# A change to a kernel

A Trainium2 kernel in Tile. Each change is traced through the code before it is run; then its result is given, and at the end why.

## The inputs

From the reference program:

~~~python
D_MODEL = 1024
BATCH = 1
SEQ = 1024
DEPTH = 1
CHUNK = 64
N_META = 16
EPS = 1e-6
POOL_GROUPS = 4
POOL_WINDOWS = (2, 4, 8, 16)
POOL_WIDTH = D_MODEL // 4
POOL_GDIM = POOL_WIDTH // POOL_GROUPS
CONV_WIDTH = D_MODEL // 4
CONV_KSIZE = 31
FOX_HEADS = 8
FOX_HEAD_DIM = 64
FOX_WIDTH = FOX_HEADS * FOX_HEAD_DIM
Q_BLOCK = 128
N_BRANCH = 3
IN_SPLITS = (POOL_WIDTH, CONV_WIDTH, CONV_WIDTH, FOX_WIDTH, FOX_WIDTH, FOX_WIDTH, FOX_HEADS, N_BRANCH * D_MODEL)
N_IN = sum(IN_SPLITS)
N_GROUPS = 4
EXPERTS_PER_GROUP = 4
N_EXPERTS = N_GROUPS * EXPERTS_PER_GROUP
TOP_K = 2
EXPERT_HIDDEN = D_MODEL // 4
MAX_STREAM_OFFSET = 4096
D_RNN = D_MODEL
LRU_BLOCK_W = 256
LRU_BLOCKS = D_RNN // LRU_BLOCK_W
CONV_W = 4
LRU_C = 8.0
MLA_HEADS = 16
V_HEAD = D_MODEL // MLA_HEADS
QK_NOPE = 64
QK_ROPE = 32
QK_HEAD = QK_NOPE + QK_ROPE
Q_LORA = 768
KV_LORA = 256
ROPE_THETA = 10000.0
N_BRANCH_2 = 2
IN_SPLITS_2 = (D_RNN, D_RNN, Q_LORA, KV_LORA, QK_ROPE, N_BRANCH_2 * D_MODEL)
def setup_inputs(seed=0):
    out = dict(first_inputs(seed))
    for name, value in second_inputs(seed + 1).items():
        if name != "x":
            out[name + "_2"] = value
    return out
def setup_inputs(seed=0):
    import zlib
    import numpy as np
    out = dict(_drawn_inputs(seed))
    spreads = {}
    factors = {'router_g_b': 3.791,
     'router_e_b': 6.258,
     'lru_ba_2': 54.642,
     'lru_bx_2': 33.655,
     'q_a_g_2': 4.033,
     'kv_a_g_2': 3.708,
     'q_norm_g_2': 4.871,
     'k_norm_g_2': 4.809,
     'router_group_b_2': 17.303,
     'router_expert_b_2': 13.926}
    for name, (base, spread) in spreads.items():
        noise = np.random.default_rng([zlib.crc32(name.encode()), seed]).standard_normal(out[name].shape)
        drawn = base * np.exp(spread * noise) if base else spread * noise
        out[name] = __import__('jax').numpy.asarray(drawn.astype(out[name].dtype))
    for name, factor in factors.items():
        out[name] = (out[name] * factor).astype(out[name].dtype)
    return out
~~~

## The kernel

This version passes the check below. Parts that the changes do not touch are left out, as marked.

~~~python
from contextlib import ExitStack
import numpy as np
import concourse.bass as bass
import concourse.tile as tile
from concourse import mybir
from concourse._compat import with_exitstack
F32 = mybir.dt.float32
F32R = mybir.dt.float32r
BF = mybir.dt.bfloat16
I32 = mybir.dt.int32
AF = mybir.ActivationFunctionType
OP = mybir.AluOpType
# ... lines 13 to 15 left out
T = 1024
D = 1024
NM = 16
# ... lines 19 to 32 left out
class Side:
# ... lines 34 to 36 left out
    def add(self, tag, gen, after=-1):
        self.q.append((tag, gen, after))
    def step(self):
        tag, gen, _ = self.q[0]
        try:
            v = next(gen)
# ... lines 43 to 61 left out
class Lay:
    def __init__(self, NP, caps, order, small):
# ... lines 64 to 67 left out
        self.MS = self.most()
# ... lines 69 to 71 left out
    def most(self):
        best = 0
        for last in range(self.NP - 1, self.E):
            low = self.caps[last] + 1 if last >= self.NP else 0
            f = {0: 0}
            for p in range(last + 1):
                c, g = self.caps[p], {}
                least = low if p >= self.NP else 0
                for blocks in range(0, 9):
                    rows = max(least, c + 1 + 128 * (blocks - 1)) if blocks else least
                    if rows > T or (blocks == 0 and rows > c):
                        continue
                    for b, n in f.items():
                        k = b + blocks
                        if n + rows <= 2 * T and n + rows < g.get(k, 1 << 30):
                            g[k] = n + rows
# ... lines 88 to 90 left out
class Kern:
    def __init__(self, ctx, tc, A, out, dbg=None):
        self.ctx, self.tc, self.A, self.out, self.dbg_out = ctx, tc, A, out, dbg or {}
# ... lines 94 to 97 left out
        self.slab = ent(tc.tile_pool(name="slab", bufs=1))
# ... lines 99 to 107 left out
        return self.slab.tile([128, SLOT], dt, name="s4", tag="s4", bufs=42)
    def h(self, dt=F32):
        return self.slab.tile([128, 512], dt, name="s2", tag="s2", bufs=8)
# ... lines 111 to 116 left out
        return self.slab.tile([128, n], dt, name=f"{tag}{n}", tag=f"{tag}{n}", bufs=bufs)
# ... lines 118 to 161 left out
        ve, gp, A = self.ve, self.gp, self.A
# ... lines 163 to 214 left out
    def rstd_a(self, ss, n, width, rows=128):
        v, q = self.s(width)[:rows], self.s(width)[:rows]
# ... lines 217 to 228 left out
    def rstd(self, ss, n, width, rows=128):
        return self.rstd_b(*self.rstd_a(ss, n, width, rows))
# ... lines 231 to 266 left out
    def attn_max(self, H, half):
        qA, kA, KM, off = H["qA"], H["kA"], H["KM"], H["sh"]
        b1, b2 = (off + 384, off + 896) if off else (512, 1024)
        mx = self.MX[half][H["n"] % 2]
        for ii in range(4):
            i = 4 * half + ii
            end = off + 128 * (i + 1)
            ch = [(0, min(b1, end), 0)]
            if end > b1:
                ch.append((b1, min(b2, end), min(b1, end - 256)))
            if end > b2:
                ch.append((b2, end, end - 256))
# ... lines 279 to 307 left out
    def attn_stream(self, units, side, lag=2):
        pend, later = [], []
        def pv(it):
            H, U, half, j, rows, c, pf, first, last = it
# ... lines 312 to 314 left out
            self.mm(o[:66, c:], H["v"](j)[:rows], pf[:rows, c:], first, last and not c)
# ... lines 316 to 323 left out
        for u, (tag, geth, half) in enumerate(units):
            side.unit = u
            side.ensure(tag)
            H = geth()
# ... lines 328 to 330 left out
            U = {}
            for n, j in enumerate(order):
                diag = j >= 4 * half
                start = 128 * j - sh - q0
                rows = min(128, q0 + 512 + sh - 128 * j)
# ... lines 336 to 339 left out
                ksl = slice(128 * j, 128 * j + rows)
                qsl = slice(q0 + c, q0 + 512)
                for i, (k, q, K) in enumerate(H["P"]):
                    self.mm(s[:rows, c:], k[:K, ksl], q[:K, qsl], i == 0,
                            i == len(H["P"]) - 1 and not (diag and H["mT"] is not None))
                if diag and H["mT"] is not None:
                    e = min(start + 128, 512)
                    self.mm(s[:rows, c:e], self.idb[:rows, :rows], H["mT"][:rows, 128 + c - start:128 + e - start],
# ... lines 348 to 350 left out
                self.ac.activation(pf[:rows, c:], s[:rows, c:], AF.Exp)
                if diag and H["mT"] is None:
                    self.ac.activation(pf[64:128, start:start + 64], self.zb[64:128, 0:1].to_broadcast([64, 64]), AF.Copy)
                pend.append((H, U, half, j, rows, c, pf, n == 0, n == len(order) - 1))
# ... lines 355 to 368 left out
    def pair_stream(self, units, side, lag):
        pend, later, blk = [], [], 0
        def pv(it):
            Hs, U, half, j, rows, c, pf, first, last = it
# ... lines 373 to 375 left out
            for hh, H in enumerate(Hs):
                self.te.matmul(o[64 * hh:64 * hh + 64, c:], H["v"](j)[:rows], pf[:rows, hh, c:],
# ... lines 378 to 386 left out
        for u, (tag, geth, half) in enumerate(units):
# ... lines 388 to 390 left out
            H = Hs[0]
# ... lines 392 to 395 left out
            for n, j in enumerate(order):
                diag = j >= 4 * half
                start = 128 * j - sh - q0
                rows = min(128, q0 + 512 + sh - 128 * j)
                c = max(0, start)
                ext = 256 - (512 - c) if 64 < 512 - c < 256 else 0
                ksl = slice(128 * j, 128 * j + rows)
                qsl = slice(q0 + c - ext, q0 + 512)
                pf = self.t()[:, :1024].rearrange("p (h q) -> p h q", h=2)
                for hh, H in enumerate(Hs):
                    s = self.p()
                    for i, (k, q, K) in enumerate(H["P"]):
                        self.mm(s[:rows, c - ext:], k[:K, ksl], q[:K, qsl], i == 0,
                                i == len(H["P"]) - 1 and not (diag and H["mT"] is not None))
                    if diag and H["mT"] is not None:
                        e, z = min(start + 128, 512), c - ext
                        self.mm(s[:rows, z:e], self.idb[:rows, :rows], H["mT"][:rows, 128 + z - start:128 + e - start],
                                False, True)
                    self.ac.activation(pf[:rows, hh, c:], s[:rows, c:], AF.Exp)
# ... lines 415 to 422 left out
                elif n == 1:
                    U["acc"] = acc = self.t()[:, :1024].rearrange("p (h q) -> p h q", h=2)
                    eng.tensor_copy(acc[:, :, :c], prev[:, :, :c])
                    eng.tensor_tensor(acc[:rows, :, c:], prev[:rows, :, c:], pf[:rows, :, c:], op=OP.add)
                    prev = None
                else:
                    eng.tensor_tensor(acc[:rows, :, c:], acc[:rows, :, c:], pf[:rows, :, c:], op=OP.add)
                pend.append((Hs, U, half, j, rows, c, pf, n == 0, n == len(order) - 1))
# ... lines 431 to 465 left out
        A = self.A
# ... lines 467 to 501 left out
    def u_one(self):
        A, te, ac, ve = self.A, self.te, self.ac, self.ve
# ... lines 504 to 556 left out
        def rest():
            ss = self.s(4)
            for i in range(4):
                self.sumsq(xs[4 + i][:, :D], ss[:, i:i + 1])
                if i % 2:
                    yield
            r = self.rstd(ss, D, 4)
            for i in range(4):
                ve.tensor_scalar(xs[4 + i][:, :D], xs[4 + i][:, :D], r[:, i:i + 1], None, op0=OP.mult)
                if i % 2:
                    yield
            ps = self.p()
            for k in range(8):
                te.transpose(ps[:, k * NM:(k + 1) * NM], mt[:NM, k * 128:(k + 1) * 128], self.idn[:NM, :NM])
            for k in range(8):
                pk = ps[:, k * NM:(k + 1) * NM]
                ac.activation(self.uh[k][:, 0:NM], pk, AF.Copy, scale=g[:, k:k + 1])
                ve.scalar_tensor_tensor(self.ul[k][:, 0:NM], pk, g[:, k:k + 1], self.uh[k][:, 0:NM],
                                        op0=OP.mult, op1=OP.subtract)
            yield
            for k in range(8):
                ps = self.p()
                for i in range(4):
                    te.transpose(ps[:, i * 128:(i + 1) * 128], xs[4 + i][:, k * 128:(k + 1) * 128], self.idn)
                evac(k, ps, 1)
                if k % 4 == 3:
                    yield
        z = rest()
        for _ in v:
            next(z, None)
    def v_one(self):
        A, ve, ac = self.A, self.ve, self.ac
# ... lines 589 to 595 left out
        for grp, bs in ((0, (1, 2, 3)), (1, (1, 2, 3)), (0, (0,)), (1, (0,)), (0, (4, 5, 6, 7, 8)), (1, (4, 5, 6, 7, 8))):
            nc_, a = (264, 8) if grp == 0 else (256, 0)
            for b in bs:
                rows = 128 if b < 8 else NM
                cs = slice(b * 128, b * 128 + rows)
                p0 = self.p()
                for k in range(8):
# ... lines 603 to 605 left out
                    for u, w in ((uh, wh), (uh, wl), (ul, wh)):
                        f, e = k == 0 and u is uh and w is wh, k == 7 and u is ul
                        self.mm(p0[:rows, :nc_], u, w[:, o:o + nc_], f, e)
                o = (b % 2) * 528 + grp * 264
                hv = V[b // 2][:rows, o:o + 264].rearrange("p (h c) -> p h c", h=4)
                pv = p0[:rows, a:a + 256].rearrange("p (h c) -> p h c", h=4)
                ac.activation(hv[:, :, 0:64], pv, AF.Copy)
                self.gp.tensor_copy(hv[:, :, 64:66], self.one16[:rows, 0:4, :])
                if grp == 0:
                    ve.tensor_add(fg[:rows, b, :], p0[:rows, 0:8], bf[:rows, :])
# ... lines 616 to 619 left out
    def forget(self):
# ... lines 621 to 635 left out
        for b in range(9):
            rows = 128 if b < 8 else NM
            ps = self.p()
            self.te.transpose(ps[:8, :rows], lfv[:rows, b, :], self.idn[:rows, :rows])
            c0 = b * 128
            ac.activation(fr[:8, c0:c0 + rows], ps[:8, :rows], AF.Copy, scale=-1.0)
        F = self.t()
        on = self.t()
# ... lines 644 to 683 left out
        for _ in range(2):
# ... lines 685 to 703 left out
    def prep_one(self, KQ, SE, h, half, Hs):
# ... lines 705 to 707 left out
        if half == 0:
            qA, qB, kA, kB = SE[h % 2]
            H = Hs[h] = dict(n=h, qA=qA, qS=qB, kA=kA, kS=kB, KM=66, KF=67, sh=NM, ad=AD1, mQ=self.mQ1, mT=self.mT1,
# ... lines 711 to 716 left out
        H = Hs[h]
# ... lines 718 to 731 left out
    def make_ys(self):
        self.ys = {}
        z = self.t()
        self.ve.memset(z, 0.0)
        for lay in self.lays:
            ys = self.ys[lay.E] = self.d([lay.RB + lay.MS * 128, D], F32, f"ys{lay.E}")
            for b in range(lay.MS):
                if b % 3 == 0:
                    yield
                self.sy.dma_start(ys[lay.RB + b * 128:lay.RB + (b + 1) * 128, :], z[:, :D])
    def attn_one(self):
# ... lines 743 to 761 left out
        for pr in range(4):
            if pr == 2:
                self.LD, self.LS = 1, 1
                SE[0] = self.sets(64, 67)
                for half in range(2):
                    for _ in prep(0, half):
                        pass
# ... lines 769 to 783 left out
    def attn_units(self, heads, prep, Hs, done):
# ... lines 785 to 791 left out
        for n, h in enumerate(heads):
            def geth(h=h, end=n == len(heads) - 1):
                H = Hs[h]
# ... lines 795 to 809 left out
    def pair_units(self, pairs, prep, Hs, done):
# ... lines 811 to 816 left out
        def ready(n, hs):
            late = []
            def go(x):
# ... lines 820 to 824 left out
                late.append([PUT, *x[1:]])
                return max(v, 0)
            for half in range(2):
                for g, tag in [(prep(h, half), None) for h in hs] + [
                        (mx(h, half), (n, half) if h % 2 else None) for h in hs]:
                    for v in g:
                        if v < 0:
                            late.append([PUT, g, tag])
                            break
                        yield v
                        for x in late:
                            x[0] -= 1
                        if late and late[0][0] <= 0:
                            v = go(late.pop(0))
                            if v:
                                yield v
            while late:
                yield -1
                go(late.pop(0))
# ... lines 844 to 859 left out
        A, ac, ve = self.A, self.ac, self.ve
# ... lines 861 to 893 left out
        A, ac, ve, cw = self.A, self.ac, self.ve, self.cw
# ... lines 895 to 943 left out
        A, ac, ve = self.A, self.ac, self.ve
# ... lines 945 to 982 left out
    def merge_one(self):
# ... lines 984 to 991 left out
        def branch(W, o, ys, nk, g, first, m):
            pa, pb = self.ytile(W, o, ys, nk)
# ... lines 994 to 1017 left out
        for _ in zero:
            pass
# ... lines 1020 to 1033 left out
    def ytile(self, W, o, ys, nk):
        wh, wl = W
        pa, pb = self.p(), self.p()
        for k in range(nk):
            ks = slice(o + k * 128, o + k * 128 + 128)
            for w, j in ((wh, 0), (wh, 1), (wl, 0)):
                f, e = k == 0 and w is wh and j == 0, k == nk - 1 and w is wl
                self.mm(pa, w[:, ks], ys[k][j][:, 0:512], f, e)
                self.mm(pb, w[:, ks], ys[k][j][:, 512:1024], f, e)
# ... lines 1043 to 1065 left out
    def mix_out(self, resid, g_ffn, lay, tag, kept=None):
        ac, ve, te = self.ac, self.ve, self.te
        E = lay.E
# ... lines 1069 to 1072 left out
        vs = self.d([T, D], F32, "vs" + tag)
# ... lines 1074 to 1079 left out
        def router(todo):
            vs = []
            for i, h, r in todo:
# ... lines 1083 to 1089 left out
                vs.append(vT)
            yield
            ps = self.p()
            n = len(vs) * 128
            for j, vT in enumerate(vs):
# ... lines 1095 to 1097 left out
            vs = vT = None
# ... lines 1099 to 1143 left out
        rest = []
        def evac(i, p0, p1):
# ... lines 1146 to 1172 left out
            self.gp.dma_start(vs[rs, :], v[:, :D])
# ... lines 1174 to 1178 left out
        for i in range(G, 8):
# ... lines 1180 to 1184 left out
            for k in range(8):
# ... lines 1186 to 1190 left out
                if i == 7 and k == 3:
                    ch = self.choose(L, lay, 4, 7, R_)
# ... lines 1193 to 1204 left out
            if i == 4:
                R_ = self.route_new(lay)
# ... lines 1207 to 1210 left out
            if i == 5:
                ch = self.choose(L, lay, 0, 4, R_)
# ... lines 1213 to 1219 left out
        for _ in todo:
            pass
        c7 = self.choose(L, lay, 7, 8, R_)
        next(ev)
        next(c7)
        self.LS, self.LD = 0, 6 * lay.NP - 1
# ... lines 1226 to 1231 left out
        return vs, self.route(L, lay, R_, tag)
    def choose(self, L, lay, t0, t1, R):
        ac, ve, te = self.ac, self.ve, self.te
        W = 192
        E, n = lay.E, t1 - t0
        EG = E // 4
        arena, at = self.t(), [0]
# ... lines 1239 to 1272 left out
            ve.tensor_tensor(R["A"][:, k, ts, :].rearrange("p t (g j) -> p t g j", g=4),
                             ohg[:, :, :, None].to_broadcast([128, n, 4, EG]),
                             ohs[k][:, :, None, :].to_broadcast([128, n, 4, EG]), op=OP.mult)
# ... lines 1276 to 1284 left out
        bt = self.slab.tile([128, 2 * SLOT], BF, name="s4", tag="s4", bufs=42)
# ... lines 1286 to 1294 left out
            ve.tensor_tensor(C2[:, k, :, 1, :], R["A"][:, k, ts, :], bc(self.tid[:, ts], E), op=OP.mult)
# ... lines 1296 to 1302 left out
    def route_new(self, lay):
        E, sm, ve, gp = lay.E, self.slab, self.ve, self.gp
# ... lines 1305 to 1325 left out
        for src, dst in ((self.io[:, :E], R["kb"]), (pm, R["kc"])):
            gp.tensor_scalar(dst, src, float(-lay.NP), -131072.0, op0=OP.add, op1=OP.mult)
# ... lines 1328 to 1330 left out
        while p < E:
            q = p
            while q < E and lay.caps[q] == lay.caps[p]:
                q += 1
            gp.memset(R["cap"][:, p:q], float(lay.caps[p]))
            gp.tensor_scalar(R["base"][:, p:q], self.io[:, p:q], float(-p), float(lay.caps[p]),
                             op0=OP.add, op1=OP.mult)
            gp.tensor_scalar(R["base"][:, p:q], R["base"][:, p:q], float(lay.base[p]), None, op0=OP.add)
            p = q
        return R
    def route(self, L, lay, R, tag):
        ve, te = self.ve, self.te
        E, W, sm = lay.E, 192, self.slab
# ... lines 1344 to 1367 left out
        r = dict(lay=lay, idx=idx)
        R["ix"] = None
        r["gen"] = self.route_rest(L, lay, R, tag, r, tr, ar, bt)
        return r
    def route_rest(self, L, lay, R, tag, r, tr, ar, bt):
        ac, ve, te, gp = self.ac, self.ve, self.te, self.gp
        E, MS, RB = lay.E, lay.MS, lay.RB
# ... lines 1375 to 1394 left out
        for _ in range(4):
# ... lines 1396 to 1402 left out
        for _ in range(4):
# ... lines 1404 to 1408 left out
        at = self.t()
# ... lines 1410 to 1433 left out
        slot = sm.tile([128, 16], I32, name="slot", tag="slot", bufs=1)
        ve.tensor_copy(slot, sl)
        nr = sm.tile([128, 1], I32, name="nr", tag="nr", bufs=1)
        ve.tensor_copy(nr, tab[:, 3, E - 1:E])
        yield
        ve.tensor_scalar(sl, sl, float(-RB), None, op0=OP.add)
        floor(sl, 128, lb)
        ve.scalar_tensor_tensor(sl, lb, -128.0, sl, op0=OP.mult, op1=OP.add)
        yield
        C1 = self.t()[:, :16 * MS].rearrange("p (a b) -> p a b", b=MS)
        C2 = self.t(BF)[:, :32 * MS].rearrange("p (a c b) -> p a c b", c=2, b=MS)
        ve.tensor_tensor(C1, self.io[:, None, :MS].to_broadcast([128, 16, MS]),
                         lb[:, :, None].to_broadcast([128, 16, MS]), op=OP.is_equal)
        ac.activation(C2[:, :, 0, :], C1, AF.Copy, scale=self.pcol[:, 0:1])
        ve.tensor_tensor(C2[:, :, 1, :], C1, self.tid[:, :, None].to_broadcast([128, 16, MS]), op=OP.mult)
        C1 = None
        yield
        R1 = self.slab.tile([128, 2 * SLOT], BF, name="s4", tag="s4", bufs=42)[:, :2048]
        R1 = R1.rearrange("p (a b) -> p a b", b=128)
        for h in range(2):
            ve.tensor_tensor(R1[:, 8 * h:8 * h + 8], self.io[:, None, :128].to_broadcast([128, 8, 128]),
                             sl[:, h * 8:h * 8 + 8, None].to_broadcast([128, 8, 128]), op=OP.is_equal)
            yield
        for _ in range(4):
            yield
        ps = self.p()
        for a in range(16):
            te.matmul(ps[:, :2 * MS], R1[:, a, :], C2[:, a].rearrange("p c b -> p (c b)"), start=a == 0, stop=a == 15)
        C2 = R1 = None
        ixf = mk(MS)
        ve.tensor_copy(ixf, ps[:, :MS])
        ve.scalar_tensor_tensor(ixf, ps[:, MS:2 * MS], 128.0, ixf, op0=OP.mult, op1=OP.add)
        lix = sm.tile([128, MS], I32, name="lix", tag="lix", bufs=1)
        ve.tensor_copy(lix, ixf)
        ps = None
        yield
        cw = sm.tile([128, 16], F32, name="cw", tag="cw", bufs=1)
        dg = mk(32).rearrange("p (t g) -> p t g", g=4)
        ve.tensor_tensor(dg, L[:, :, 0:4], R["gm"][:, :, None].to_broadcast([128, 8, 4]), op=OP.subtract)
        ac.activation(dg, dg, AF.Exp)
        pg, d, q = (mk(8) for j in range(3))
        ve.tensor_reduce(pg, dg, axis=AX.X, op=OP.add)
        ve.reciprocal(pg, pg)
        ve.tensor_sub(d, R["m2"], R["m1"])
        ac.activation(d, d, AF.Exp)
        ve.tensor_scalar(q, d, 1.0, None, op0=OP.add)
        ve.reciprocal(q, q)
        ve.tensor_mul(cw[:, 0:8], pg, q)
        ve.tensor_mul(cw[:, 8:16], cw[:, 0:8], d)
        yield
        cmp = self.t()[:, :MS * E].rearrange("p (a b) -> p a b", b=E)
        ve.tensor_tensor(cmp, tab[:, 3, None, :].to_broadcast([128, MS, E]),
                         self.io[:, :MS, None].to_broadcast([128, MS, E]), op=OP.is_le)
        ei, p4 = mk(MS), mk(1)
        ve.tensor_reduce(ei, cmp, axis=AX.X, op=OP.add)
        ve.tensor_scalar(ei, ei, float(E - 1), None, op0=OP.min)
        yield
        wf = mk(6 * MS).rearrange("p (m c) -> p m c", c=6)
        ve.tensor_scalar(p4, self.pcol, 4.0, None, op0=OP.mult)
        for kk in range(6):
            ve.tensor_scalar(wf[:, :, kk], ei, 512.0 if kk < 4 else 256.0, float(kk) if kk < 4 else 128.0 * (kk - 4),
                             op0=OP.mult, op1=OP.add)
        ve.tensor_scalar(wf[:, :, 0:4], wf[:, :, 0:4], p4, None, op0=OP.add)
        ve.tensor_scalar(wf[:, :, 4:6], wf[:, :, 4:6], self.pcol, None, op0=OP.add)
        wi = sm.tile([128, MS, 6], I32, name="wi" + tag, tag="wi" + tag, bufs=1)
        ve.tensor_copy(wi, wf)
        r.update(slot=slot, nr=nr, lix=lix, cw=cw, wi=wi)
    def plan_moe(self, w1, w3, w2, lay, box):
        a1 = w1.rearrange("e (p kk k) h -> e kk p (k h)", kk=4, k=2)
        a3 = w3.rearrange("e (p kk k) h -> e kk p (k h)", kk=4, k=2)
        a2 = w2.rearrange("e (k p) d -> e k p d", k=2)
        lo, hi, al = (lambda t: t[:, 0:512]), (lambda t: t[:, 512:1024]), (lambda t: t[:, 0:1024])
        val = {}
        def src(a, p, k):
            if p < lay.NP:
                return a[p, k]
            def go(dst):
                if p not in val:
                    val.clear()
                    val[p] = self.nc.values_load(
                        box["r"]["idx"][0:1, 2, p:p + 1], engines=[mybir.EngineType.SP], min_val=0, max_val=lay.E - 1)
                self.sy.dma_start(dst, a[bass.ds(val[p], 1), k].rearrange("o p f -> (o p) f"))
            return go
        for p in lay.order:
            for kk in range(4):
# ... lines 1519 to 1525 stand in the diff
        ys = self.ys[lay.E]
        X, Hn, HT, XG, WK = {}, {}, {}, {}, {}
        def gather(b):
            XG[b] = []
            for j, (s, n) in enumerate(lay.units(b)):
                x = self.t()
                gp.indirect_dma_start(out=x[:n, :D], out_offset=None, in_=vs,
                                      in_offset=bass.IndirectOffsetOnAxis(ap=r["idx"][:n, j, b:b + 1], axis=0))
                XG[b].append((x[:n], self.idn[:n, :n], s, n))
        def xT(b):
            X[b] = []
            for x, idn, s, n in XG.pop(b):
                if n <= small:
                    xx = self.t(F32R)[:, :16 * n].rearrange("p (k j n) -> p k j n", k=8, j=2)
                    ps = self.p()
                    for k in range(8):
                        te.transpose(ps[:, k * n:(k + 1) * n], x[:, k * 128:(k + 1) * 128], idn)
                    pv = ps[:, :8 * n].rearrange("p (k n) -> p k n", k=8)
                    ac.activation(xx[:, :, 0, :], pv, AF.Copy)
                    ve.tensor_sub(xx[:, :, 1, :], pv, xx[:, :, 0, :])
                    X[b].append((xx, None, s, n))
                    continue
                xh, xl = self.t(F32R), self.t(F32R)
                m = 512 // n
                for q in range(0, 8, m):
                    ps, w = self.p(), min(m, 8 - q) * n
                    for k in range(q, min(q + m, 8)):
                        te.transpose(ps[:, (k - q) * n:(k - q + 1) * n], x[:, k * 128:(k + 1) * 128], idn)
                    sl = slice(q * n, q * n + w)
                    ac.activation(xh[:, sl], ps[:, :w], AF.Copy)
                    ve.tensor_sub(xl[:, sl], ps[:, :w], xh[:, sl])
                X[b].append((xh, xl, s, n))
        def up(b):
            U = X.pop(b)
            P = [self.p() for _ in U]
            for kk in range(4):
                wh, wl = self.w()
                next(gen, None)
                for k in range(2):
                    for ps, (xh, xl, s, n) in zip(P, U):
                        c = 2 * kk + k
                        if xl is None:
                            ops = [(xh[:, c].rearrange("p j n -> p (j n)"), w) for w in (wh, wl)]
                        else:
                            ops = [(x[:, c * n:(c + 1) * n], w) for x, w in ((xh, wh), (xh, wl), (xl, wh))]
                        m = 2 * n if xl is None else n
                        for j, (x, w) in enumerate(ops):
                            rhs = w[:, :1024].rearrange("p (w k h) -> p w k h", w=2, k=2)[:, :, k, :]
                            te.matmul(ps[:m].rearrange("p (w h) -> p w h", w=2), x, rhs,
                                      start=c == 0 and j == 0, stop=c == 7 and j == len(ops) - 1)
            Hn[b] = []
            for ps, (_, xl, s, n) in zip(P, U):
                h = self.h()
                if xl is None:
                    ac.activation(h[:n], ps[n:2 * n], AF.Copy)
                    ve.tensor_add(h[:n], ps[:n], h[:n])
                    ac.activation(h[:n, 0:256], h[:n, 0:256], AF.Silu)
                    ve.tensor_mul(h[:n, 256:512], h[:n, 0:256], h[:n, 256:512])
                else:
                    ac.activation(h[:n, 0:256], ps[:n, 0:256], AF.Silu)
                    ve.tensor_mul(h[:n, 256:512], h[:n, 0:256], ps[:n, 256:512])
                Hn[b].append((h, s, n))
        def hT(b):
            HT[b] = []
            for h, s, n in Hn.pop(b):
                ps = self.p()
                for k in range(2):
                    te.transpose(ps[:, k * n:(k + 1) * n], h[:n, 256 + k * 128:256 + (k + 1) * 128], self.idn[:n, :n])
                t = self.h(F32R)
                tv = t.rearrange("p (k j n) -> p k j n", k=2, j=2)[:, :, :, :n]
                if n <= small:
                    tv = t[:, :4 * n].rearrange("p (k j n) -> p k j n", k=2, j=2)
                pv = ps[:, 0:2 * n].rearrange("p (k n) -> p k n", k=2)
                ac.activation(tv[:, :, 0, :], pv, AF.Copy)
                ve.tensor_sub(tv[:, :, 1, :], pv, tv[:, :, 0, :])
                t = tv
                HT[b].append((t, s, n))
        def down(b):
            W = WK.pop(b)
            for t, s, n in HT.pop(b):
                p0, p1 = self.p(), self.p()
                for k in range(2):
                    wh, wl = W[k]
                    if n <= small:
                        m, ops = 2 * n, [(t[:, k].rearrange("p j n -> p (j n)"), w) for w in (wh, wl)]
                    else:
                        hh, hl = t[:, k, 0, :], t[:, k, 1, :]
                        m, ops = n, ((hh, wh), (hh, wl), (hl, wh))
                    for j, (a, w) in enumerate(ops):
                        f, e = k == 0 and j == 0, k == 1 and j == len(ops) - 1
                        self.mm(p0[:m], a, w[:, 0:512], f, e)
                        self.mm(p1[:m], a, w[:, 512:1024], f, e)
                y = self.t()
                for ps, o in ((p0, 0), (p1, 512)):
                    if n <= small:
                        ac.activation(y[:n, o:o + 512], ps[n:2 * n], AF.Copy)
                        ve.tensor_add(y[:n, o:o + 512], ps[:n], y[:n, o:o + 512])
                    else:
                        ac.activation(y[:n, o:o + 512], ps[:n], AF.Copy)
                gp.dma_start(ys[s:s + n, :], y[:n, :D])
        O = lay.order
        gen = r.pop("gen")
        gather(O[0])
        gather(O[1])
        self.LS = MLP
        self.w_ahead()
        self.LS, self.LD = MLS, MLD[lay.E]
        xT(O[0])
        for i, b in enumerate(O):
            if i + 2 < len(O):
                gather(O[i + 2])
            if i + 1 < len(O):
                xT(O[i + 1])
            if i:
                hT(O[i - 1])
            if i == len(O) - 1:
                self.LS, self.LD = 2, 4
# ... lines 1643 to 1648 stand in the diff
                down(O[i - 1])
        hT(O[-1])
        down(O[-1])
        return ys
    def moe_rest(self, r, vs, ys, w1, w3, w2):
        ac, ve, te, gp = self.ac, self.ve, self.te, self.gp
        lay = r["lay"]
        g1 = w1.rearrange("e (p kk k) h -> (e p kk) (k h)", kk=4, k=2)
        g3 = w3.rearrange("e (p kk k) h -> (e p kk) (k h)", kk=4, k=2)
        g2 = w2.rearrange("e r d -> (e r) d")
        def gather(dst, src, ix):
            gp.indirect_dma_start(out=dst, out_offset=None, in_=src,
                                  in_offset=bass.IndirectOffsetOnAxis(ap=ix, axis=0))
        n = r["n"]
        with self.tc.For_i(0, n, 1) as i:
            ix, wx = self.s(1, I32, tag="lx", bufs=1), self.s(6, I32, tag="lw", bufs=1)
            ve.tensor_copy(ix, r["lix"][:, bass.ds(i, 1)])
            ve.tensor_copy(wx, r["wi"][:, bass.ds(i, 1), :].rearrange("p o c -> p (o c)"))
            x = self.t()
            gather(x[:, :D], vs, ix[:, 0:1])
            xh, xl = self.t(F32R), self.t(F32R)
            for q in range(2):
                ps = self.p()
                for k in range(4):
                    kk = 4 * q + k
                    te.transpose(ps[:, k * 128:(k + 1) * 128], x[:, kk * 128:(kk + 1) * 128], self.idn)
                self.split(ps, xh[:, q * 512:q * 512 + 512], xl[:, q * 512:q * 512 + 512])
            ps = self.p()
            for kk in range(4):
                st, wh, wl = self.t(), self.t(F32R), self.t(F32R)
                gather(st[:, 0:512], g1, wx[:, kk:kk + 1])
                gather(st[:, 512:1024], g3, wx[:, kk:kk + 1])
                self.split(st[:, :D], wh[:, :D], wl[:, :D])
                for k in range(2):
                    ks = slice((2 * kk + k) * 128, (2 * kk + k) * 128 + 128)
                    for a, w in ((xh, wh), (xh, wl), (xl, wh)):
                        te.matmul(ps.rearrange("p (w h) -> p w h", w=2), a[:, ks],
                                  w[:, :1024].rearrange("p (w k h) -> p w k h", w=2, k=2)[:, :, k, :],
                                  start=kk == 0 and k == 0 and a is xh and w is wh,
                                  stop=kk == 3 and k == 1 and a is xl)
            h = self.h()
            ac.activation(h[:, 0:256], ps[:, 0:256], AF.Silu)
            ve.tensor_mul(h[:, 256:512], h[:, 0:256], ps[:, 256:512])
            ps = self.p()
            for k in range(2):
                te.transpose(ps[:, k * 128:(k + 1) * 128], h[:, 256 + k * 128:256 + (k + 1) * 128], self.idn)
            t = self.h(F32R)
            self.split(ps[:, 0:256], t[:, 0:256], t[:, 256:512])
            p0, p1 = self.p(), self.p()
            for k in range(2):
                st, wh, wl = self.t(), self.t(F32R), self.t(F32R)
                gather(st[:, :D], g2, wx[:, 4 + k:5 + k])
                self.split(st[:, :D], wh[:, :D], wl[:, :D])
                hh, hl = t[:, k * 128:k * 128 + 128], t[:, 256 + k * 128:256 + k * 128 + 128]
                for a, w in ((hh, wh), (hh, wl), (hl, wh)):
                    f, e = k == 0 and a is hh and w is wh, k == 1 and a is hl
                    self.mm(p0, a, w[:, 0:512], f, e)
                    self.mm(p1, a, w[:, 512:1024], f, e)
            y = self.t()
            ac.activation(y[:, 0:512], p0, AF.Copy)
            ve.tensor_copy(y[:, 512:1024], p1)
            self.sy.dma_start(ys[bass.ds(i * 128 + lay.RB, 128), :], y[:, :D])
    def fetch(self, i, r, ys):
        t = []
        for k in range(2):
            y = self.t()
            self.gp.indirect_dma_start(out=y[:, :D], out_offset=None, in_=ys,
                                       in_offset=bass.IndirectOffsetOnAxis(
                                           ap=r["slot"][:, 8 * k + i:8 * k + i + 1], axis=0))
            t.append(y)
        return t
    def combine(self, i, r, t):
        h = self.hk[i]
        for k in range(2):
            self.ve.scalar_tensor_tensor(h[:, :D], t[k][:, :D], r["cw"][:, 8 * k + i:8 * k + i + 1], h[:, :D],
                                         op0=OP.mult, op1=OP.add)
        return h
    def plan_two(self):
        A = self.A
        wk = A["w_in_2"][0].rearrange("(k p) c -> p k c", p=128)
# ... lines 1729 to 1763 left out
    def join(self, r, ys):
        A, ve, ac, te = self.A, self.ve, self.ac, self.te
# ... lines 1766 to 1768 left out
        for i in range(AH):
            F[i] = self.fetch(i, r, ys)
# ... lines 1771 to 1782 left out
        late = []
        def flush():
            while late:
                sumsq(*late.pop(0))
        def first():
            for i in range(8):
# ... lines 1789 to 1795 left out
                late.append((h[:, :D], ss[:, c:c + 1]))
# ... lines 1797 to 1800 left out
                late.append((y0[:, :D], ss[:, 2 + c:3 + c]))
                X[i] = y0
                h = y0 = y1 = None
                if i + AH < 8:
                    F[i + AH] = self.fetch(i + AH, r, ys)
# ... lines 1806 to 1877 left out
        for _ in range(6):
# ... lines 1879 to 1913 left out
        A, ac, ve = self.A, self.ac, self.ve
# ... lines 1915 to 2039 left out
        A, ac, ve, lt = self.A, self.ac, self.ve, self.lt
# ... lines 2041 to 2087 left out
        A, ac, ve = self.A, self.ac, self.ve
# ... lines 2089 to 2196 left out
    def q_kv(self):
# ... lines 2198 to 2202 left out
        pend, at = [], []
# ... lines 2204 to 2311 left out
        for ip, _ in enumerate(query(0)):
# ... lines 2313 to 2316 left out
        for _ in stage1(0, self.w(), S, early):
            pass
        b = stage2(0, S)
        for _ in query(1):
# ... lines 2321 to 2354 left out
        def rest(h0=h0, k=stage2(3, prev)):
            yield from h0
            yield from k
        a = b = h0 = None
        self.kv_last = rest()
# ... lines 2360 to 2367 left out
    def prep_two(self, RW, SE, h, half, Hs):
        ac, ve = self.ac, self.ve
        pr, hh = divmod(h, 2)
        if half == 0:
            qA, qB, kA, kB = SE[h % 4]
            H = Hs[h] = dict(n=h, qA=qA, qB=qB, kA=kA, kB=kB, KM=96, KF=97, sh=0, ad=AD2, mQ=None, mT=None,
                             P=((kA, qA, 97), (kA, qB, 96), (kB, qA, 96)))
            def v(j, o=66 * h):
                return self.v2[j][:, o:o + 64]
            H["v"] = v
        H = Hs[h]
        sl = slice(half * 512, half * 512 + 512)
        raw = RW[(pr, half)]
        for src, a, b in ((raw[0], "kA", "kB"), (raw[1], "qA", "qB")):
            ps = self.p()
            for i in range(4):
                o = i * 192 + hh * 96
                self.te.transpose(ps[:96, i * 128:(i + 1) * 128], src[:, o:o + 96], self.idn)
            if a == "kA":
                ve.tensor_copy(H[a][:96, sl], ps[:96])
                ve.tensor_sub(H[b][:96, sl], ps[:96], H[a][:96, sl])
            else:
                ac.activation(H[a][:96, sl], ps[:96], AF.Copy, scale=self.qcol[:96])
                ve.scalar_tensor_tensor(H[b][:96, sl], ps[:96], self.qcol[:96], H[a][:96, sl],
                                        op0=OP.mult, op1=OP.subtract)
            yield 550
        raw = None
        if hh:
            del RW[(pr, half)]
            if pr < 7:
                self.raw_two(RW, pr + 1, half)
    def attn_two(self):
        ve, gp = self.ve, self.gp
        self.ms = self.d([8, 128, T], F32, "ms")
        Y, (Hs, RW, SE), RL = {}, self.a2, self.RL2
        self.a2 = self.RL2 = None
        def done(half, pv, acc, c):
            if half == 0:
                Y[c] = (self.t(), [])
            y, accs = Y[c]
            self.ac.activation(y[:, half * 512:half * 512 + 512], pv, AF.Copy)
            accs.append(acc)
            if not half:
                if c == 7:
                    self.mix_ahead(range(6))
                return ()
            Y.pop(c)
            ya, g1 = self.t(), self.t()
            self.sy.dma_start(ya[:, :T], self.yas[c])
            self.sy.dma_start(g1[:, :T], self.g1s[c])
            def fin():
                self.attn_norm(y, RL[c % 2][1], y)
                if c == 0:
                    self.dbg("yb2", y[:, :T])
                ve.tensor_tensor(y[:, :T], y[:, :T], g1[:, :T], op=OP.mult)
                gp.tensor_tensor(y[:, :T], y[:, :T], ya[:, :T], op=OP.add)
                gp.dma_start(self.ms[c], y[:, :T])
            return self.attn_tail(accs, RL[c % 2], fin)
        self.pair_units(8, lambda h, half: self.prep_two(RW, SE, h, half, Hs), Hs, done)
        self.v2 = None
    def run(self):
        A = self.A
        l1, l2 = self.lays = (
            Lay(2, [192] * 9 + [128] * 7, [0, 1, 9, 2, 10, 3, 4, 11, 5, 12, 6, 13, 7, 14, 8, 15], 64),
            Lay(3, [128] * 3 + [192] + [128] * 3 + [96] * 4 + [80] * 6 + [64] * 10 + [48] * 5, list(range(32)), 0))
        b1, b2 = {}, {}
        self.plan_one()
        self.plan_moe(A["exp_w1"][0], A["exp_w3"][0], A["exp_w2"][0], l1, b1)
        self.plan_two()
        self.plan_moe(A["w_gate_2"][0], A["w_up_2"][0], A["w_down_2"][0], l2, b2)
        self.consts()
        self.u_one()
        self.dbg("uT0", self.uh[0].bitcast(F32)[:, NM:NM + T])
        self.attn_one()
        self.LD, self.LS = 3, 1
        self.dbg("yc0", self.ycs[0])
        self.conv_pool_in()
        self.mix_load(A["router_g"][0], A["router_e"][0], A["router_g_b"][0], A["router_e_b"][0],
                      A["norm2_g"][0], 16)
        self.merge_one()
        self.uh = self.ul = None
# ... lines 2449 to 2456 stand in the diff
        self.LD, self.LS = 2, 2
        self.latents()
        self.LD, self.LS = 5, 3
        self.mix_load(A["router_group_w_2"][0], A["router_expert_w_2"][0], A["router_group_b_2"][0],
                      A["router_expert_b_2"][0], A["norm_ffn_g_2"][0], 32)
        self.q_kv()
        self.attn_two()
        kept = self.d([T, D], F32, "kept")
        vs, b2["r"] = self.mix_out(self.x2, A["norm_ffn_g_2"][0], l2, "2", kept)
        def rows():
# ... lines 2467 to 2474 stand in the diff
            self.sy.dma_start(self.out[0][i * 128:(i + 1) * 128, :], h[:, :D])
            if i + 6 < 8:
                F[i + 6] = self.fetch(i + 6, b2["r"], ys)
@with_exitstack
def tile_two_blocks(ctx, tc, args, out, dbg=None):
    Kern(ctx, tc, args, out, dbg).run()
_INS = ["x", "meta", "norm1_g", "w_in", "b_forget", "pool_w", "pool_b", "pool_scale", "conv_w", "conv_b",
        "conv_ln_g", "conv_ln_b", "w_out_a", "w_out_b", "w_out_c", "w_o", "norm2_g", "router_g", "router_g_b",
        "router_e", "router_e_b", "exp_w1", "exp_w3", "exp_w2", "final_g", "positions_2", "norm_mix_g_2", "w_in_2",
        "conv_w_2", "conv_b_2", "lru_wa_2", "lru_ba_2", "lru_wx_2", "lru_bx_2", "lru_lambda_2", "q_a_g_2", "w_uq_2",
        "kv_a_g_2", "w_ukv_2", "q_norm_g_2", "k_norm_g_2", "w_out_2", "norm_ffn_g_2", "router_group_w_2",
        "router_group_b_2", "router_expert_w_2", "router_expert_b_2", "w_gate_2", "w_up_2", "w_down_2"]
def kernel(**inputs):
    import concourse.bacc as _bacc
    from concourse.bass_utils import run_bass_kernel_spmd as _run
    nc = _bacc.Bacc("TRN2", target_bir_lowering=False, num_devices=1)
    arrays, args = {}, {}
    for name in _INS:
        a = np.ascontiguousarray(inputs[name])
        arrays[f"in_{name}"] = a
        args[name] = nc.dram_tensor(f"in_{name}", a.shape, mybir.dt.from_np(a.dtype), kind="ExternalInput").ap()
    out = nc.dram_tensor("out_0", (1, T, D), F32, kind="ExternalOutput").ap()
    with tile.TileContext(nc) as tc:
        tile_two_blocks(tc, args, out)
    r = _run(nc, [arrays], core_ids=[0])
    return r.results[0]["out_0"]
~~~

## The check

Each version is built for the chip and then run in the instruction-level simulator with its race detector on. The run must end, and the outputs must be finite and agree with the reference within bounds. A version can fail by a data race, a semaphore race, a deadlock, NaN or inf, wrong values, a read of memory that it has not written, or a refusal by the build. The simulator fills memory that was never written with NaN and refuses most reads of bytes that still belong to an earlier tile. Tile gives a tile its slot at its first write; tiles of one tag take their slots in the order in which the code first writes them, while other ready work may be reordered; a deadlock over slots is found when the kernel is built.

## Change 1, to the kernel above

~~~diff
--- before.py
+++ after.py
@@ -1519,7 +1519,7 @@
                 self.w_add([(lo, src(a1, p, kk)), (hi, src(a3, p, kk))], 1024)
             for k2 in range(2):
                 self.w_add([(al, src(a2, p, k2))], 1024, k2 == 1)
-    def moe(self, r, vs, late=None):
+    def moe(self, r, vs, late, rest):
         ac, ve, te, gp = self.ac, self.ve, self.te, self.gp
         lay = r["lay"]
         small = lay.small
@@ -1643,6 +1643,9 @@
                 if late:
                     late()
                 r["n"] = self.nc.values_load(r["nr"][0:1, 0:1], min_val=0, max_val=lay.MS)
+                for _ in gen:
+                    pass
+                rest(r, ys)
             up(b)
             WK[b] = [self.w() for _ in range(2)]
             if i:
@@ -2449,8 +2452,8 @@
         vs, b1["r"] = self.mix_out(A["x"][0], A["norm2_g"][0], l1, "1")
         def gains():
             self.fg = (self.bcast(A["final_g"], D, self.t()), self.col(A["norm_mix_g_2"][0], 8))
-        ys = self.moe(b1["r"], vs, gains)
-        self.moe_rest(b1["r"], vs, ys, A["exp_w1"][0], A["exp_w3"][0], A["exp_w2"][0])
+        ys = self.moe(b1["r"], vs, gains, lambda r, ys: self.moe_rest(
+            r, vs, ys, A["exp_w1"][0], A["exp_w3"][0], A["exp_w2"][0]))
         self.LS, self.LD = 1, 3
         self.join(b1["r"], ys)
         self.lru()
@@ -2467,8 +2470,8 @@
             self.hk = [self.t() for _ in range(8)]
             for i, h in enumerate(self.hk):
                 self.sy.dma_start(h[:, :D], kept[i * 128:(i + 1) * 128, :])
-        ys = self.moe(b2["r"], vs, rows)
-        self.moe_rest(b2["r"], vs, ys, A["w_gate_2"][0], A["w_up_2"][0], A["w_down_2"][0])
+        ys = self.moe(b2["r"], vs, rows, lambda r, ys: self.moe_rest(
+            r, vs, ys, A["w_gate_2"][0], A["w_up_2"][0], A["w_down_2"][0]))
         F = {i: self.fetch(i, b2["r"], ys) for i in range(6)}
         for i in range(8):
             h = self.combine(i, b2["r"], F.pop(i))
~~~

### Trace

**Step 1. The hunks.**
- Hunk 1: the signature becomes `def moe(self, r, vs, late, rest)`. It touches no buffer.
- Hunk 2: in the branch `if i == len(O) - 1`, after `r["n"]` is loaded, `gen` is drained and `rest(r, ys)` is called. The whole `For_i` of `moe_rest` now stands before the last `up(b)`. Touched: tags `s4` (42 slots) and `s2` (8 slots), the PSUM tiles of `self.p()`, the small tiles `lx` and `lw`, and rows of `ys` from `lay.RB`.
- Hunks 3 and 4: both callers pass a lambda around `moe_rest` and drop the later call.

**Step 2. Names and arguments.** Both calls give four arguments: `self.moe(b1["r"], vs, gains, lambda r, ys: ...)` and the same with `rows`. Inside `moe`, `ys = self.ys[lay.E]` and `gen = r.pop("gen")` are assigned before the loop over `O`. The lambda reads `vs` from `run` when it is called. For layer 1 that happens inside the first `moe`, before `vs, b2["r"] = ...` rebinds the name. Each layer gathers from its own `vs`, and its weights are named explicitly.

**Step 3. Is the routing data ready at the new place?** `moe_rest` reads `r["n"]`, `r["lix"]` and `r["wi"]`. The last two appear only in `r.update(slot=slot, nr=nr, lix=lix, cw=cw, wi=wi)`, the last line of `route_rest`. The line before the drain already reads `r["nr"]`, a key from that same update, so the generator must have ended by then: each `up` steps it four times, giving 60 steps over 15 blocks in layer 1 and 124 over 31 in layer 2. The new drain therefore does nothing. `r["n"]` is set before the call, with `max_val=lay.MS`.

**Step 4. The loop's rows against the rows still to be written.** After the loop, `down(O[-2])` and `down(O[-1])` run `gp.dma_start(ys[s:s + n, :], y[:n, :D])`. The loop writes `ys[bass.ds(i * 128 + lay.RB, 128), :]`.
- Trip 0 covers RB to RB+127, a middle trip i starts at RB+128i, and the last possible trip, MS-1, ends at RB+128·MS-1. The tensor has `lay.RB + lay.MS * 128` rows, so all stay in bounds.
- `make_ys` zeroes exactly the region from RB. The values of `lay.units(b)` are left out, but the zeroing split shows that the fixed blocks lie below RB.
- The loop reads `vs`, not `ys`. The `ys` reads by `fetch` come after `moe` returns, hence after both kinds of writer in code order.

The DMAs go out on different queues, and the Trainium skill says that DMAs are ordered only by completion semaphores. Here the ordering comes from dependencies tracked on `ys`, and the dynamic slice does not remove the tensor from tracking. Whether the loop or the last `down` comes first does not change any byte.

**Step 5. Which tiles now live across the loop?** At the call for the last block:
- `X[O[-1]]` was filled by `xT` one trip earlier. Layer 1 ends on block 15, cap 128, greater than `small` 64; if that is one unit, it holds `xh` and `xl`, two `s4` slots. Layer 2 ends on cap 48 with `small` 0, again two.
- `WK[O[-2]]` holds two pairs, four slots.
- `HT[O[-2]]` was made by `hT(O[i - 1])`, in `s2`.
- `XG` is empty, because gathers stop at i+2.
- Up to nine slots go to the residual rows and `gains` in layer 1, if `hk` is resident, or eight to `rows` in layer 2.
- The prefetched weights remain.

None of these is written inside the loop, so a repeated body does not disturb them. The tiles for `ps`, `P`, `p0` and `p1` of the surrounding blocks have been consumed in code order: `up(O[-2])` and `hT(O[-2])` have read theirs. No PSUM tile crosses the loop with a later reader.

**Step 6. Can the slots run out?** A loop tile waiting on a slot that is released only after the loop would be a build-time deadlock.
- Loop demand in `s4`: `x` until the transposes, then `xh`, `xl` with `st`, `wh`, `wl`. Five must coexist; later `st`, `wh`, `wl` and `y` need fewer.
- In `s2`: `h` and `t`, two, beside one or two of `HT`, against 8.
- In layer 2 the plan is the final one in `run`. At the last block at most four up pairs and two down pairs remain, 12 slots when all are split, and staging replaces pairs rather than adding. 12 + 4 + 2 + 8 = 26, plus 5 is 31 of 42.
- In layer 1 prefetch can reach into `plan_two`. `MLD` and `MLS` are left out, so the total cannot be formed. A comparison helps: a middle trip such as order 9 then 2 holds `X[b]`, `X[b+1]`, the gathered rows of `b+2`, and two `WK` sets at once during `down`. The last trip lacks `X[b+1]`, the gathered rows and the second `WK` set, at least two, one and four slots. It gains `gains`, one slot. About six are freed against a need of five. `self.LS, self.LD = 2, 4` has also been set before the loop, and no `self.w()` runs inside it to add more.

This closes with arithmetic in layer 2 and only by comparison in layer 1.

**Step 7. A register across the loop.** `plan_moe` keeps `val[p]`, loaded on SP, for the pieces of one expert. If some piece of the last expert is issued before the loop and some after it, the value from `values_load` is used on both sides. Nothing in the loop rewrites `val`, and its weights come through `indirect_dma_start` on `wx`. The value is a loaded one, not a raw register being reassigned. The line `if p not in val` keeps it valid for that `p`.

**Step 8. Legality and neighbours inside the loop.** The body is unchanged: PSUM is read by ACT and VectorE only, GpSimd issues gathers between DRAM and SBUF, and `self.mm(p0, a, w[:, 0:512], f, e)` starts and ends its group within the trip. The Trainium skill says that a first matmul clears the `has_written` bits of its whole bank, on the quadrants it writes; no accumulation is open outside, since `up(b)` begins its groups with `start=c == 0 and j == 0` after the loop.

**Step 9. Removed call.** The old call stood before `self.LS, self.LD = 1, 3` and `self.join`. `join` needs `ys`, `slot` and `cw`, all still written by `moe`. The final loop in `run` is the same case. In layer 2, `rows` loads `hk` before the loop and `combine` reads it after; the loop does not name it.

**Step 10. Weighing.** No ordering, naming or row fault was found. The riskiest new access is the loop's `s4` allocation while `X[O[-1]]`, `WK[O[-2]]` and prefetched weights stay live; it closes on `if i + 2 < len(O)` and `if i + 1 < len(O)`, which leave that trip without a new gather or `xT`. The remaining risk is a slot deadlock in layer 1, whose depth constants are not printed. The forecast is that the version passes.

Verdict before the run: it passes the check (chance of passing: 75 in 100).

### Result

The version deadlocked.

~~~text
DeadlockException: Deadlock detected!
Tile s4_9493 (needed by I-9477, BassTileLoopBlock from kernel.py::1666) is waiting for a slot of tag 's4' (without tag= or offset=, a tile's tag is its name) of pool 'slab' (bufs=42); only 26 of that tag's slots are held (by s4_5938, s4_5940, s4_5942, s4_6185, s4_6205, s4_6317, s4_6477, s4_6623, s4_9319, s4_9320, s4_9360, s4_9363, s4_9364, s4_9377, s4_9379, s4_9380, s4_9393, s4_9395, s4_9396, s4_9417, s4_9419, s4_9420, s4_9423, s4_9425, s4_9426, s4_9459), but this control-flow block can't start until as many are free as its body uses.
If the tiles on a line above must be live at the same time, raise bufs= for their tag or give some of them another tag.
  line 2500, in kernel: with tile.TileContext(nc) as tc:
~~~

## Trying a fix

The message says that the `For_i` block of `moe_rest` cannot start: 26 of the 42 `s4` slots are held, so 16 are free, fewer than its body uses. Step 6 counted five tiles live at one instant, but the block needs its slots before it starts. The body makes `x`, `xh`, `xl`, four `st, wh, wl` triples, two more triples and `y`: 3 + 12 + 6 + 1 = 22. Change 1's line `rest(r, ys)` puts that demand before the last `up(b)`, where `X[O[-1]]`, `WK[O[-2]]`, likely the residual rows and `gains`, and prefetched weights hold slots that only later code frees. A repair has to bring the body to at most 16. Two reused triples give 3 + 6 + 1 = 10, keep the loop early and leave the weight prefetch alone; cutting the prefetch would rest on left-out constants.

~~~diff
--- before.py
+++ after.py
@@ -1678,6 +1678,7 @@
                 self.split(ps, xh[:, q * 512:q * 512 + 512], xl[:, q * 512:q * 512 + 512])
             ps = self.p()
+            W = [(self.t(), self.t(F32R), self.t(F32R)) for _ in range(2)]
             for kk in range(4):
-                st, wh, wl = self.t(), self.t(F32R), self.t(F32R)
+                st, wh, wl = W[kk % 2]
                 gather(st[:, 0:512], g1, wx[:, kk:kk + 1])
                 gather(st[:, 512:1024], g3, wx[:, kk:kk + 1])
@@ -1700,5 +1701,5 @@
             p0, p1 = self.p(), self.p()
             for k in range(2):
-                st, wh, wl = self.t(), self.t(F32R), self.t(F32R)
+                st, wh, wl = W[k]
                 gather(st[:, :D], g2, wx[:, 4 + k:5 + k])
                 self.split(st[:, :D], wh[:, :D], wl[:, :D])
~~~

The body now makes ten `s4` tiles, so even with 26 held the total is 36 of 42. Each rewrite of a triple waits, by tracked dependencies, for the split and matmuls that read it, and the `wh` identity tests for `start` still hold. Layer 2 comes to 26 + 10 = 36 by step 6's count. Left open are the PSUM and `s2` demands of the same block, six and two tiles, and a shortage later in layer 1 that the first one hid. Chance of passing: 82 in 100.

The patched version passed the check.

The run confirms that ten `s4` tiles in the body let the build finish and that both layers give correct values with the loop before the last `up(b)`; the patched version was not run on a chip. It does not show that 22 was the need reported: the message shows only that the need was above the 16 free slots. The body did not have to come down to 16, as the try says; releasing enough of the 26 held slots before the loop would also have met the message's rule. The patch cures the fault and keeps the whole change. It gives up overlap: a third weight triple must wait until the first is read. "Likely the residual rows" rests on left-out lines.

## Why change 1 failed

The deciding rule comes from the message: a control-flow block "can't start until as many are free as its body uses". The slots are asked for together, before the first trip, so tiles held for code behind the loop count against it in full.

Before the change, `moe_rest` was called after `moe` had returned. The last `up` and `down` calls then stood ahead of the loop, and their tiles could be freed without it.

On a chip. The build stops while the instructions are being ordered, so no program exists and nothing reaches a chip.

The trace in hindsight. Step 6 went wrong. It asked the right question and then wrote "Five must coexist", taking the loop's need as the peak of live tiles inside a trip. Counting the `self.t()` calls that one pass through the body of `moe_rest` makes gives 22.

With that figure the step's own layer 2 estimate becomes 26 + 22 = 48, over 42, instead of 31. With the patched version's ten it is 36. The layer 1 comparison also falls: "About six are freed against a need of five" sets six against a need that is likely 22.

Step 6 also held that "staging replaces pairs rather than adding". Held groups such as `s4_9377, s4_9379, s4_9380` do not show otherwise: they fit the staging tile of a later piece beside the pair of an earlier one.

Step 10 named a layer 1 slot deadlock as the remaining risk but closed it on the absence of new gathers. The message does not name the layer; that the stopped loop is layer 1's is inferred from code order and from the last held tile, `s4_9459`, which fits the one `self.t()` of `gains`. In layer 2 the patched version passes in the early place with the smaller body.

To carry over. When a change moves a `For_i` loop, enlarges its body or keeps more tiles live across it, add, for each tag, the slots its body uses to the other tiles written before the loop whose last readers run after it; the sum must fit in `bufs`. The number of the tag's tiles that the body makes, with any outer ones that it reads or writes, is a safe upper figure for its use. The message does not say how a slot that the body uses again is counted, so a sum over `bufs` made with that figure is a warning and not yet a proof of a deadlock.
